# Expert-phase opening reworked: second-place gathers, expert windows, the late modulation row and its buffer

A Trainium2 kernel in raw Bass, reviewed for correctness before it was run.

## The reference

~~~python
import math
import jax
import jax.numpy as jnp
from jax import lax
import numpy as np
D_MODEL = 1024
BATCH = 1
SEQ = 256
DEPTH = 2
GRID_W = 64
CTX_LEN = 256
N_MIXERS = 2
N_ATTN_LAYERS = (DEPTH + 1) // 2
N_POOL_LAYERS = DEPTH // 2
N_MOD = 6
N_HEADS = 8
HEAD_DIM = 64
V_DIM = 2 * HEAD_DIM
ROPE_THETA = 10000.0
Q_BLOCK = 128
POOL_WINDOWS = (2, 4, 8, 16)
N_POOL_GROUPS = 4
POOL_GROUP_DIM = D_MODEL // N_POOL_GROUPS
N_EXPERTS = 32
N_EXPERT_GROUPS = 4
EXPERTS_PER_GROUP = N_EXPERTS // N_EXPERT_GROUPS
TOP_K = 2
D_EXPERT = D_MODEL // 2
MOE_BLOCK = 256
NORM_EPS = 1e-6
kernel_name = 'hybrid_diffattn_pool_moe_dit'
def rms_norm(x, gain):
    xf = x.astype(jnp.float32)
    y = xf * lax.rsqrt(jnp.mean(xf * xf, axis=-1, keepdims=True) + NORM_EPS)
    return (y * gain.astype(jnp.float32)).astype(x.dtype)
def modulate(h, shift, scale):
    return h * (1 + scale) + shift
def rope_2d_tables(n_tokens, dtype):
    rows = n_tokens // GRID_W
    row = jnp.repeat(jnp.arange(rows, dtype=jnp.float32), GRID_W)
    col = jnp.tile(jnp.arange(GRID_W, dtype=jnp.float32), rows)
    half = HEAD_DIM // 2
    inv_freq = ROPE_THETA ** (-jnp.arange(0, half, 2, dtype=jnp.float32) / half)
    ang_r = row[:, None] * inv_freq
    ang_c = col[:, None] * inv_freq
    ang = jnp.concatenate([ang_r, ang_r, ang_c, ang_c], axis=-1)
    return jnp.cos(ang).astype(dtype), jnp.sin(ang).astype(dtype)
def apply_rope_2d(x, cos, sin):
    x1, x2, x3, x4 = jnp.split(x, 4, axis=-1)
    rot = jnp.concatenate([-x2, x1, -x4, x3], axis=-1)
    return x * cos + rot * sin
def diff_attention(h, hc, w_in, w_out, q_gain, k_gain, lam, lam_init, sub_gain, cos, sin, ctx_out):
    B, L, D = h.shape
    C = hc.shape[1]
    def qk_heads(t, n):
        return t.reshape(B, n, N_HEADS, 2, HEAD_DIM).transpose(0, 2, 3, 1, 4)
    def v_heads(t, n):
        return t.reshape(B, n, N_HEADS, V_DIM).transpose(0, 2, 1, 3)
    q, k, v = jnp.split(h @ w_in, 3, axis=-1)
    q = apply_rope_2d(rms_norm(qk_heads(q, L), q_gain), cos, sin)
    k = apply_rope_2d(rms_norm(qk_heads(k, L), k_gain), cos, sin)
    v = v_heads(v, L)
    kc, vc = jnp.split(hc @ w_in[:, D:], 2, axis=-1)
    kc = rms_norm(qk_heads(kc, C), k_gain)
    vc = v_heads(vc, C)
    k_all = jnp.concatenate([k, kc], axis=3)
    v_all = jnp.concatenate([v, vc], axis=2)
    scale = HEAD_DIM ** -0.5
    def attend(q_blk, keys, vals):
        s = jnp.einsum('bhmqd,bhmkd->bhmqk', q_blk, keys).astype(jnp.float32) * scale
        p = jax.nn.softmax(s, axis=-1)
        w = (p[:, :, 0] - lam * p[:, :, 1]).astype(vals.dtype)
        return jnp.einsum('bhqk,bhkv->bhqv', w, vals)
    def finish(o):
        o = rms_norm(o, sub_gain) * (1 - lam_init)
        return o.reshape(o.shape[0], o.shape[1], N_HEADS * V_DIM) @ w_out
    n_blk = L // Q_BLOCK
    q_blocks = q.reshape(B, N_HEADS, 2, n_blk, Q_BLOCK, HEAD_DIM).transpose(3, 0, 1, 2, 4, 5)
    o = lax.map(lambda qb: attend(qb, k_all, v_all), q_blocks)
    y = finish(o.transpose(1, 0, 3, 2, 4).reshape(B, L, N_HEADS, V_DIM))
    yc = None
    if ctx_out:
        qc = rms_norm(qk_heads(hc @ w_in[:, :D], C), q_gain)
        yc = finish(attend(qc, kc, vc).transpose(0, 2, 1, 3))
    return y, yc
def pool_mixer(h, w_in, w_group, ch_scale, w_out):
    B, L, D = h.shape
    u = h @ w_in
    cs = jnp.concatenate([jnp.zeros((B, 1, D), jnp.float32),
                          jnp.cumsum(u.astype(jnp.float32), axis=1)], axis=1)
    t = jnp.arange(L)
    outs = []
    for g, win in enumerate(POOL_WINDOWS):
        sl = slice(g * POOL_GROUP_DIM, (g + 1) * POOL_GROUP_DIM)
        lo = jnp.maximum(t - win // 2, 0)
        hi = jnp.minimum(t + win // 2, L)
        cs_g = cs[:, :, sl]
        mean = (jnp.take(cs_g, hi, axis=1) - jnp.take(cs_g, lo, axis=1)) / (hi - lo).astype(jnp.float32)[None, :, None]
        d = (mean - u[:, :, sl].astype(jnp.float32)).astype(h.dtype)
        outs.append(d @ w_group[g])
    y = jnp.concatenate(outs, axis=-1) * ch_scale
    return y @ w_out
def route(h_flat, router_w, router_b):
    n = h_flat.shape[0]
    logits = (h_flat @ router_w).astype(jnp.float32) + router_b.astype(jnp.float32)
    probs = jax.nn.softmax(logits, axis=-1).reshape(n, N_EXPERT_GROUPS, EXPERTS_PER_GROUP)
    group_score = lax.top_k(probs, TOP_K)[0].sum(-1)
    g_sel = jnp.argmax(group_score, axis=-1)
    in_group = probs[jnp.arange(n), g_sel]
    vals, idx = lax.top_k(in_group, TOP_K)
    experts = g_sel[:, None] * EXPERTS_PER_GROUP + idx
    gates = vals / jnp.sum(vals, axis=-1, keepdims=True)
    return experts, gates
def moe(h_flat, router_w, router_b, w_gate, w_up, w_down):
    n, d = h_flat.shape
    experts, gates = route(h_flat, router_w, router_b)
    a = n * TOP_K
    flat_e = experts.reshape(-1)
    flat_tok = jnp.repeat(jnp.arange(n, dtype=jnp.int32), TOP_K)
    flat_gate = gates.reshape(-1)
    order = jnp.argsort(flat_e)
    sorted_e = flat_e[order]
    counts = jnp.bincount(flat_e, length=N_EXPERTS)
    padded = (counts + MOE_BLOCK - 1) // MOE_BLOCK * MOE_BLOCK
    start = jnp.cumsum(counts) - counts
    pad_end = jnp.cumsum(padded)
    pad_start = pad_end - padded
    dest = pad_start[sorted_e] + jnp.arange(a) - start[sorted_e]
    n_blocks = -(-a // MOE_BLOCK) + N_EXPERTS
    n_slots = n_blocks * MOE_BLOCK
    slot_tok = jnp.full((n_slots,), n, jnp.int32).at[dest].set(flat_tok[order])
    slot_gate = jnp.zeros((n_slots,), jnp.float32).at[dest].set(flat_gate[order])
    block_start = jnp.arange(n_blocks) * MOE_BLOCK
    block_e = jnp.minimum(jnp.sum(pad_end[None, :] <= block_start[:, None], axis=1), N_EXPERTS - 1)
    h_pad = jnp.concatenate([h_flat, jnp.zeros((1, d), h_flat.dtype)], axis=0)
    xs = h_pad[slot_tok].reshape(n_blocks, MOE_BLOCK, d)
    def expert_block(args):
        xb, e = args
        return (jax.nn.silu(xb @ w_gate[e]) * (xb @ w_up[e])) @ w_down[e]
    ys = lax.map(expert_block, (xs, block_e)).reshape(n_slots, d)
    ys = ys * slot_gate[:, None].astype(ys.dtype)
    return jax.ops.segment_sum(ys, slot_tok, num_segments=n + 1)[:n]
def setup_inputs(seed: int = 0) -> dict:
    key = jax.random.key(seed)
    ks = jax.random.split(key, 26)
    f32 = jnp.float32
    D = D_MODEL
    G = POOL_GROUP_DIM
    def nrm(k, shape, scale):
        return jax.random.normal(k, shape, f32) * scale
    return {
        'x': nrm(ks[0], (BATCH, SEQ, D), 1.0),
        'c': nrm(ks[1], (BATCH, D), 1.0),
        'ctx': nrm(ks[2], (BATCH, CTX_LEN, D), 1.0),
        'c_ctx': nrm(ks[3], (D,), 1.0),
        'ada_w': nrm(ks[4], (DEPTH, D, N_MOD * D), 0.5 * D ** -0.5),
        'ada_b': nrm(ks[5], (DEPTH, N_MOD * D), 0.01),
        'norm1_g': 1.0 + nrm(ks[6], (DEPTH, D), 0.05),
        'norm2_g': 1.0 + nrm(ks[7], (DEPTH, D), 0.05),
        'attn_w_in': nrm(ks[8], (N_ATTN_LAYERS, D, 3 * D), D ** -0.5),
        'attn_w_out': nrm(ks[9], (N_ATTN_LAYERS, N_HEADS * V_DIM, D), (N_HEADS * V_DIM) ** -0.5),
        'attn_q_gain': 1.0 + nrm(ks[10], (N_ATTN_LAYERS, HEAD_DIM), 0.05),
        'attn_k_gain': 1.0 + nrm(ks[11], (N_ATTN_LAYERS, HEAD_DIM), 0.05),
        'attn_lq1': nrm(ks[12], (N_ATTN_LAYERS, HEAD_DIM), 0.1),
        'attn_lk1': nrm(ks[13], (N_ATTN_LAYERS, HEAD_DIM), 0.1),
        'attn_lq2': nrm(ks[14], (N_ATTN_LAYERS, HEAD_DIM), 0.1),
        'attn_lk2': nrm(ks[15], (N_ATTN_LAYERS, HEAD_DIM), 0.1),
        'attn_sub_gain': 1.0 + nrm(ks[16], (N_ATTN_LAYERS, V_DIM), 0.05),
        'pool_w_in': nrm(ks[17], (N_POOL_LAYERS, D, D), D ** -0.5),
        'pool_w_group': nrm(ks[18], (N_POOL_LAYERS, N_POOL_GROUPS, G, G), G ** -0.5),
        'pool_scale': 1.0 + nrm(ks[19], (N_POOL_LAYERS, D), 0.1),
        'pool_w_out': nrm(ks[20], (N_POOL_LAYERS, D, D), D ** -0.5),
        'router_w': nrm(ks[21], (D, N_EXPERTS), D ** -0.5),
        'router_b': nrm(ks[22], (N_EXPERTS,), 0.01),
        'moe_w_gate': nrm(ks[23], (DEPTH, N_EXPERTS, D, D_EXPERT), D ** -0.5),
        'moe_w_up': nrm(ks[24], (DEPTH, N_EXPERTS, D, D_EXPERT), D ** -0.5),
        'moe_w_down': nrm(ks[25], (DEPTH, N_EXPERTS, D_EXPERT, D), D_EXPERT ** -0.5),
    }
def reference(x, c, ctx, c_ctx, ada_w, ada_b, norm1_g, norm2_g,
              attn_w_in, attn_w_out, attn_q_gain, attn_k_gain,
              attn_lq1, attn_lk1, attn_lq2, attn_lk2, attn_sub_gain,
              pool_w_in, pool_w_group, pool_scale, pool_w_out,
              router_w, router_b, moe_w_gate, moe_w_up, moe_w_down):
    B, L, D = x.shape
    cos, sin = rope_2d_tables(L, x.dtype)
    c_act = jax.nn.silu(c)
    cc_act = jax.nn.silu(c_ctx)
    for i in range(DEPTH):
        kind = i % N_MIXERS
        j = i // N_MIXERS
        update_ctx = any(l % N_MIXERS == 0 for l in range(i + 1, DEPTH))
        need_ctx_in = (kind == 0) or update_ctx
        mod = (c_act @ ada_w[i] + ada_b[i])[:, None, :]
        sh1, s1, g1, sh2, s2, g2 = jnp.split(mod, N_MOD, axis=-1)
        h = modulate(rms_norm(x, norm1_g[i]), sh1, s1)
        if need_ctx_in:
            mod_c = cc_act @ ada_w[i] + ada_b[i]
            csh1, cs1, cg1, csh2, cs2, cg2 = jnp.split(mod_c, N_MOD, axis=-1)
            hc = modulate(rms_norm(ctx, norm1_g[i]), csh1, cs1)
        if kind == 0:
            lam_init = 0.8 - 0.6 * math.exp(-0.3 * i)
            f32 = jnp.float32
            lam = (jnp.exp(jnp.sum(attn_lq1[j].astype(f32) * attn_lk1[j].astype(f32)))
                   - jnp.exp(jnp.sum(attn_lq2[j].astype(f32) * attn_lk2[j].astype(f32))) + lam_init)
            y, yc = diff_attention(h, hc, attn_w_in[j], attn_w_out[j], attn_q_gain[j], attn_k_gain[j],
                                   lam, lam_init, attn_sub_gain[j], cos, sin, update_ctx)
        else:
            y = pool_mixer(h, pool_w_in[j], pool_w_group[j], pool_scale[j], pool_w_out[j])
            yc = pool_mixer(hc, pool_w_in[j], pool_w_group[j], pool_scale[j], pool_w_out[j]) if update_ctx else None
        x = x + g1 * y
        h2 = modulate(rms_norm(x, norm2_g[i]), sh2, s2)
        if update_ctx:
            ctx = ctx + cg1 * yc
            h2c = modulate(rms_norm(ctx, norm2_g[i]), csh2, cs2)
            tokens = jnp.concatenate([h2.reshape(-1, D), h2c.reshape(-1, D)], axis=0)
            out = moe(tokens, router_w, router_b, moe_w_gate[i], moe_w_up[i], moe_w_down[i])
            x = x + g2 * out[:B * L].reshape(B, L, D)
            ctx = ctx + cg2 * out[B * L:].reshape(ctx.shape)
        else:
            out = moe(h2.reshape(-1, D), router_w, router_b, moe_w_gate[i], moe_w_up[i], moe_w_down[i])
            x = x + g2 * out.reshape(B, L, D)
    return x
_drawn_inputs = setup_inputs
def setup_inputs(seed=0):
    import zlib
    import numpy as np
    out = dict(_drawn_inputs(seed))
    spreads = {}
    factors = {'attn_q_gain': 5.665, 'attn_lq2': 8.0, 'router_b': 3.139}
    for name, (base, spread) in spreads.items():
        noise = np.random.default_rng([zlib.crc32(name.encode()), seed]).standard_normal(out[name].shape)
        drawn = base * np.exp(spread * noise) if base else spread * noise
        out[name] = jnp.asarray(drawn.astype(out[name].dtype))
    for name, factor in factors.items():
        out[name] = (out[name] * factor).astype(out[name].dtype)
    return out
~~~

## The kernel before

This version passed the check below.

Parts that the change does not touch are left out, as marked.

~~~python
import math
from contextlib import ExitStack
import numpy as np
import concourse.bass as bass
from concourse import mybir
F32 = mybir.dt.float32
BF16 = mybir.dt.bfloat16
F32R = mybir.dt.float32r
I32 = mybir.dt.int32
ALU = mybir.AluOpType
ACT = mybir.ActivationFunctionType
AX = mybir.AxisListType.X
P = 128
D = 1024
KC = D // P
SEQ = 256
NT = SEQ // P
HEADS, HD = 8, 64
EPS = 1e-6
LAM_INIT = 0.8 - 0.6 * math.exp(-0.3 * 0)
SCALE = HD ** -0.5
NE, NG, PER_G = 32, 4, 8
FF = 512
SLOTS = 64
OVER = (2 * SEQ) // (SLOTS + 1)
PAIR = 2 * SLOTS
BODY = 6
TURNS = NE // BODY
HALF = SEQ
WINDOWS = (2, 4, 8, 16)
POOL_ORDER = (6, 7, 4, 5, 2, 3, 0, 1)
PAD = max(WINDOWS) // 2
UP = SEQ + 2 * PAD
C_ID, C_TRI, C_ONES, C_SEL = 0, 128, 256, 384
C_IOTA = 512
C_STACK = C_IOTA + HALF
C_W4 = C_STACK + 32
C_W32 = C_W4 + 4
C_DELTA = C_W32 + 32
N_CONST = C_DELTA + 32
C_DIAG = N_CONST
N_CONST_D = C_DIAG + 16
V_C, V_N1, V_N2, V_PS, V_SUB, V_ADA = 0, 16, 32, 48, 56, 57
N_VEC = V_ADA + 64
R_QG, R_KG, R_LQ, R_RB = 0, 64, 128, 384
N_ROW = 416
OUT_SCALE = 1 - LAM_INIT
PE_BLOCKS = (0, 1, 9, 10)
ADA_AT = {1: 9, 3: 10}
UNIT_LOADS = ((0, 2, 9), (1, 3, 10), ("k", 4, 5, 6, 7))
LATE = (8, 11)
TURN = {i: n for n, i in enumerate((0, 1, 2, 3, 4, 5, 6, 7, 9, 10, 8, 11))}
COL_PARTS = (0, 1, 3, 4)
SPREAD_PARTS = (3, 4)
SPREAD_COLS = [V_N2, V_N2 + 8] + [V_ADA + 8 * (4 * l + q) for l in range(2) for q in (2, 3)]
# ... lines 56 to 79 left out
def program(nc, x_d, ctx_d, ada_w, ada_b, w_in, w_out, pool_in, pool_grp, pool_out, router_w,
            w_gate, w_up, w_down, vec_d, row_d, const_d, rope_d, inv_n_d, out_d):
    stack = ExitStack()
    with stack:
        def sb(name, n, dt=F32):
            return stack.enter_context(nc.sbuf_tensor(name, [P, n], dt))
        def sem(name):
            return stack.enter_context(nc.semaphore(name))
        ring = sb("ring", 36864)
        X = sb("X", 2048)
        with nc.sbuf_tensor("HI", [P, 2048], F32R) as HI, nc.sbuf_tensor("AFTER_HI", [P, 4096], F32), \
                nc.sbuf_tensor("LO", [P, 2048], F32R) as LO, nc.sbuf_tensor("AFTER_LO", [P, 1536], F32), \
                nc.sbuf_tensor("PICK", [P, 512], F32R) as PICK:
            pass
        KQH = sb("KQH", 10240)
        KT = KQH[:, 0:4096]
        QT = KQH[:, 4096:6144]
        HT = KQH[:, 6144:10240]
        TMP = sb("TMP", 2048)
# ... lines 99 to 106 left out
        PS = stack.enter_context(nc.psum_tensor("PS", [P, 8, 512], F32))
# ... lines 108 to 132 left out
        spread_l = ra[:, 0:768]
        probs = ring[:, work + 1024:work + 3072].rearrange("p (b m n) -> p b m n", b=2, m=2)
        wmix = ring[:, work + 3072:work + 4096].rearrange("p (b n) -> p b n", b=2)
        wT = ring[:, work + 4096:work + 5120].rearrange("p (b c n) -> p b c n", b=2, c=4)
        o_sb = ring[:, work + 5120:work + 6144].rearrange("p (b n) -> p b n", b=8)
        ctx_sb = TMP[:, :].rearrange("p (t d) -> p t d", t=NT)
        hT = HT[:, :].rearrange("p (k t) -> p k t", k=KC)
        oT = HT[:, 2048:4096].rearrange("p (h t) -> p h t", h=HEADS)
        h2T = HT[:, 2048:4096].rearrange("p (k t) -> p k t", k=KC)
        gate_row = [TMP[:, 0:1024], TMP[:, 1024:2048], HT[:, 0:1024], TMP[:, 1024:2048]]
        late_bias = [HT[:, 0:1024], HT[:, 1024:2048]]
        kT = KT[:, :].rearrange("p (h t) -> p h t", h=HEADS)
        qT = QT[:, :].rearrange("p (h t) -> p h t", h=HEADS)
        xa = KQH[:, 0:KC * (SEQ + 1)].rearrange("p (k n) -> p k n", k=KC)
        slot = [ring[:, 12288 * i:12288 * (i + 1)] for i in range(3)]
        gu_w = [s[:, 0:8192].rearrange("p (a k f) -> p a k f", k=KC, a=2) for s in slot]
        dn_w = [s[:, 8192:12288].rearrange("p (c n) -> p c n", c=4) for s in slot]
        dn_rows = [s[:, 8192:12288].rearrange("p (a b n) -> p a b n", a=2, b=2) for s in slot]
        xd0 = 2048
        dense = KQH[:, xd0:xd0 + 4096].rearrange("p (k n) -> p k n", k=KC)
        xhi = HI[:, :].rearrange("p (t d) -> p t d", t=NT)
        xlo = LO[:, :].rearrange("p (t d) -> p t d", t=NT)
        xw = [KT[:, 1024 * b:1024 * b + 512].rearrange("p (k n) -> p k n", k=KC) for b in range(2)]
        res_t = QT[:, 0:512]
        rw = rope_g[:, 0:256].rearrange("p (k e) -> p k e", k=KC)
        part_lg = QT[:, 1792:2048]
        rbias2 = rope_g[:, 256:288]
        x_cols = [x_sb[:, t, :].rearrange("p (q k) -> p k q", k=KC) for t in range(NT)]
        sg = HT[:, 2048:2304].rearrange("p (t n) -> p t n", t=NT)
        t_sb = HT[:, 2560:3072]
        silu_sb = HT[:, 3072:3328]
        h_sb = HT[:, 3328:3584]
        h_pairs = h_sb.rearrange("p (b q) -> p q b", b=2)
        picked = PICK[:, :].rearrange("p (t n) -> p t n", t=NT)
        part = [rope_g[:, 256 * a:256 * a + 256].rearrange("p (t n) -> p t n", t=NT) for a in range(2)]
        part_d = rope_g[:, :].rearrange("p (t n) -> p t n", t=NT)
        y_sb = TMP[:, 0:1024]
        route = sb("route", 20)
        pos, gate, pcur, dpos, dpos2 = (route[:, 4 * i:4 * i + 4] for i in range(5))
        first_slot = HT[:, 2304:2304 + NE + 8].bitcast(I32)
        mhalf = sb("mhalf", 16)
        def rt(i, n=64):
# ... lines 175 to 191 left out
        squares_out = HT[:, 2048:3072]
        inv_n = TMP[:, 0:1024].rearrange("p (g t) -> p g t", g=4)
        ss0, ms0 = stat[:, 0:4], stat[:, 4:8]
        ssn, msn = stat[:, 12:14], stat[:, 14:16]
# ... lines 196 to 199 left out
        def ust(b, i, n=1):
            return stat[:, 50 + 10 * b + i:50 + 10 * b + i + n]
        def inv_z(u, m, n=1):
            return stat[:, 2 * (u % 4) + m:2 * (u % 4) + m + n]
        oss, oms = stat[:, 18:34], stat[:, 34:50]
        def col(l, what):
            c = 32 * l + 8 * what
            return cols[:, c:c + 8]
        def gather_bank(half, k):
            b = (6, 7, 3, 2, 7, 3, 2, 6)[k] if half else 4 + k % 4
            return PS[:, b, 0:HALF]
        def score_bank(u):
            return 4 + 2 * (u % 2) if u < 7 else (6, 0, 4)[u % 3]
        def fin_bank(i):
            return 0
        def bias_col(i):
            l, p = divmod(i, 6)
            c = V_ADA + 8 * (4 * l + COL_PARTS.index(p))
            return vec[:, c:c + 8]
        const_in, rows_in, vec_in, x_in, ctx_in = (sem(n) for n in ("const_in", "rows_in", "vec_in", "x_in", "ctx_in"))
        rw_in, bias0_in, bias1_in = sem("rw_in"), sem("bias0_in"), sem("bias1_in")
        late_in = [sem(f"late_in_{half}") for half in range(2)]
        unit_in = [[sem(f"unit_in_{u}_{half}") for half in range(2)] for u in range(3)]
# ... lines 223 to 257 left out
        def _(sp):
            def rows_of(w, c0, n):
                return w.rearrange("(k p) n -> p k n", p=P)[:, :, c0:c0 + n]
            def load_expert(L, e, s, freed=False):
                for part in range(2):
                    if freed:
                        sp.wait_ge((L.gu_half, L.gu_done)[part], e - 2)
                    for a, w in enumerate((w_gate, w_up)):
                        sp.dma_start(gu_w[s][:, a, 4 * part:4 * part + 4, :],
# ... lines 267 to 314 left out
            L = layers[0]
# ... lines 316 to 320 left out
            sp.wait_ge(oT_ready, 4)
            sp.wait_ge(mod_used, 10)
            load_expert(L, 2, 2)
            sp.wait_ge(ada_acc, 13)
            sp.wait_ge(op_done, 4)
            load_expert(L, 1, 1)
            for L in layers:
# ... lines 328 to 332 left out
                if L.l == 0:
                    sp.wait_ge(L.gu_done, 30)
                    sp.wait_ge(L.dn_done, 30)
                    sp.dma_start(pool_w, rows_of(pool_in[0], 0, D)).then_inc(pin_in, 16)
                    sp.dma_start(grp_w, pool_grp[0].rearrange("g (i p) n -> p g i n", p=P)).then_inc(pin_in, 16)
                    sp.wait_ge(L.gu_done, 31)
                    sp.wait_ge(L.dn_done, 31)
                    sp.dma_start(pout_w, rows_of(pool_out[0], 0, D)).then_inc(pout_in, 16)
                sp.wait_ge(L.gu_done, NE)
                sp.wait_ge(L.dn_done, NE)
                sp.wait_ge(routed, L.l + 1)
                n_ov = sp.value_load(ov_info[0:1, OVER:OVER + 1], min_val=0, max_val=OVER)
                with sp.If(n_ov > 0):
                    with sp.Fori(0, OVER) as i:
                        with sp.If(i < n_ov):
                            sp.wait_ge(L.dn_done, NE + i)
                            e = sp.value_load(ov_info[0:1, bass.ds(i, 1)], min_val=0, max_val=NE - 1)
                            s = ov_slot[L.l]
                            sp.dma_start(gu_w[s][:, 0], w_gate[L.l, bass.ds(e, 1)].rearrange("o (p k) f -> p (o k) f", p=P)).then_inc(L.ov_in, 16)
                            sp.dma_start(gu_w[s][:, 1], w_up[L.l, bass.ds(e, 1)].rearrange("o (p k) f -> p (o k) f", p=P)).then_inc(L.ov_in, 16)
                            sp.dma_start(dn_rows[s], w_down[L.l, bass.ds(e, 1)].rearrange("o (a p b) n -> p (o a) b n", a=2, b=2)).then_inc(L.ov_in, 16)
                    sp.wait_ge(L.ov_acc, 1)
                if L.l == 0:
                    L1 = layers[1]
                    sp.wait_ge(L.acc_done, 4)
                    sp.dma_start(TMP[:, 0:1024], inv_n_d[0].partition_broadcast(P)).then_inc(invn_in, 16)
                    load_late(11, 0)
                    load_expert(L1, 0, L1.slot(0))
# ... lines 361 to 368 left out
        def _(pool):
            nc.gpsimd.memset(mhalf[:, :], -0.5).then_inc(minus_half, 1)
            pool.wait_ge(minus_half, 1)
            def inverse_root(n, ap):
                pool.wait_ge(ms_ready, n + 1)
                nc.gpsimd.tensor_tensor(ap, ap, mhalf[:, 0:ap.shape[1]], ALU.pow).then_inc(pow_done, 1)
            inverse_root(0, ms0[:, 0:2])
            inverse_root(1, ms0[:, 2:4])
            for n in range(6):
                inverse_root(2 + n, msk)
            for g in range(4):
                inverse_root(8 + g, oms[:, 4 * g:4 * g + 4])
            def windows(L):
                def first_of(e):
                    if isinstance(e, int):
                        return pool.value_load(first_slot[0:1, e:e + 1], min_val=0, max_val=SLOTS * e)
                    return pool.value_load(first_slot[0:1, bass.ds(e, 1)], min_val=0, max_val=2 * SEQ)
                def copy_window(slot0, b):
                    return nc.gpsimd.tensor_copy(xw[b], KQH[:, bass.ds(slot0 + xd0, 4096)].rearrange("p (k n) -> p k n", k=KC)[:, :, 0:SLOTS])
                def window(e, b):
                    return copy_window(first_of(e), b)
                pool.wait_ge(L.slots_known, 1)
                firsts = [first_of(e) for e in (1, 2, 3)]
                pool.wait_ge(L.xs_v, 4)
                pool.wait_ge(L.xs_a, 4)
                for e, slot0 in zip((1, 2, 3), firsts):
                    if e == 1:
                        pool.wait_ge(L.xg_done, 2 * KC - 4)
                    if e == 3:
                        pool.wait_ge(L.gu_done, 2)
                    copy_window(slot0, e % 2).then_inc(L.xw_ready, 1)
                pool.wait_ge(L.xs_v, 9)
                pool.wait_ge(L.xs_a, 8)
                with pool.Fori(0, (NE - 4) // 2) as it:
                    for c in range(2):
                        pool.wait_ge(L.gu_done, 2 * it + (3 + c))
                        window(2 * it + (4 + c), c).then_inc(L.xw_ready, 1)
                pool.wait_ge(routed, L.l + 1)
                n_ov = pool.value_load(ov_info[0:1, OVER:OVER + 1], min_val=0, max_val=OVER)
                with pool.If(n_ov > 0):
                    pool.wait_ge(L.gu_done, NE)
                    with pool.Fori(0, OVER) as i:
                        with pool.If(i < n_ov):
                            pool.wait_ge(L.dn_done, NE + i)
                            window(i + NE, 0).then_inc(L.ov_xw, 1)
            for t in range(NT):
                inverse_root(12 + t, msn[:, t:t + 1])
# ... lines 416 to 422 left out
        def _(pe):
            mm, tr = nc.tensor.matmul, nc.tensor.transpose
            def ada_mm(i, u):
                if i == 0:
                    pe.wait_ge(silu_c, 1)
                else:
                    pe.wait_ge(mod_used, TURN[i])
                for half in range(2):
                    pe.wait_ge(unit_in[u][half], 16 * UNIT_LOADS[u].index(i) + 16)
# ... lines 432 to 457 left out
            def fin_start(i):
                pe.wait_ge(ada_acc, 14 + 2 * LATE.index(i) if i in LATE else 2 * (i - 1))
                pe.wait_ge(mod_used, TURN[i])
            def fin_product(i, k):
                acc = acc_of.get(i, modraw)
# ... lines 463 to 474 left out
            def first_blocks(half):
                for i in range(2):
                    if half:
                        pe.wait_ge(mod_used, 1)
                    else:
                        pe.wait_ge(silu_c, 1)
# ... lines 481 to 549 left out
            def scores(u):
# ... lines 551 to 553 left out
                elif u == 7:
                    pe.wait_ge(mod_used, 10)
                else:
                    pe.wait_ge(exp_done, u - 1 if u < 9 else u - 2)
# ... lines 558 to 712 left out
            def combine(L, y, f, done=None):
                pe.wait_ge(L.y_v, y + f + 1)
                for t in range(NT):
                    ins = mm(bank(2 * t + f), t_sb[:, P * t:P * t + P], y_sb[:, 512 * f:512 * f + 512], start=False,
                             stop=done is not None, skip_group_check=True)
                    if done is not None:
                        ins.then_inc(done, 1)
            def second_places(L, k):
                for t in range(NT):
                    gather_high(1, k, t)
                    ins = gather_low(1, k, t)
                ins.then_inc(L.xg_done, 1)
            def turn_hidden(L, e, c, it):
                pe.wait_ge(L.h_ready, e + 1)
                if c % 2:
                    pe.wait_ge(L.sg_ready, 3 * it + (c // 2 + 1))
                transposes(sg if c % 2 else None).then_inc(L.tr_done, 1)
            def gate_up_first(L, e, c, it):
                pe.wait_ge(L.gu_in[L.slot(c)], (2 * it + c // 3) * 32 + 32)
                pe.wait_ge(L.xw_ready, e)
                gate_up(L.slot(c), xw[c % 2], range(4)).then_inc(L.gu_half, 1)
            def gate_up_second(L, e, c, it):
                pe.wait_ge(L.gu2_in[L.slot(c)], (2 * it + c // 3) * 32 + 32)
                gate_up(L.slot(c), xw[c % 2], range(4, KC)).then_inc(L.gu_done, 1)
            def down_product(L, e, c, it):
                pe.wait_ge(L.t_ready, e + 1)
                pe.wait_ge(L.dn_in[L.slot(c)], (2 * it + c // 3) * 16 + 16)
                pe.wait_ge(L.y_v, 2 * e)
                down(L.slot(c)).then_inc(L.dn_done, 1)
            def sum_and_next(L, e, c, it):
# ... lines 743 to 753 left out
            def experts(L):
# ... lines 755 to 764 left out
                for k in range(KC):
                    if k >= 4:
                        pe.wait_ge((L.xs_v, L.xs_a)[k % 2], (k - 4) // 2 + 1)
                        gather_high(0, k, 0)
                        gather_low(0, k, 0)
                        gather_high(0, k, 1)
                    gather_low(0, k, 1).then_inc(L.xg_done, 1)
                pe.wait_ge(L.gu_in[L.slot(0)], 32)
                pe.wait_ge(L.xs_v, 4)
                pe.wait_ge(L.xs_a, 4)
                gate_up(L.slot(0), dense, range(4)).then_inc(L.gu_half, 1)
                pe.wait_ge(L.gu2_in[L.slot(0)], 32)
                gate_up(L.slot(0), dense, range(4, KC)).then_inc(L.gu_done, 1)
                pe.wait_ge(L.picked, 4)
                for k in range(4):
                    if k == 3:
                        pe.wait_ge(L.slots_known, 1)
                    second_places(L, k)
                pe.wait_ge(L.h_ready, 1)
                transposes(None).then_inc(L.tr_done, 1)
                pe.wait_ge(L.t_ready, 1)
                pe.wait_ge(L.xs_v, 5)
                pe.wait_ge(L.dn_in[L.slot(0)], 16)
                down(L.slot(0)).then_inc(L.dn_done, 1)
                gate_up_first(L, 1, 1, 0)
                gate_up_second(L, 1, 1, 0)
                pe.wait_ge(L.xs_a, 5)
                second_places(L, 4)
                pe.wait_ge(L.xs_v, 6)
                second_places(L, 5)
                pe.wait_ge(L.xs_a, 6)
                second_places(L, 6)
                pe.wait_ge(L.y_v, 2)
                second_places(L, 7)
                turn_hidden(L, 1, 1, 0)
                pe.wait_ge(L.xs_a, 8)
                down_product(L, 1, 1, 0)
                pe.wait_ge(L.xs_v, 8)
                pe.wait_ge(mod_used, TURN[LATE[L.l]] + 1)
                add_zero(False)
                gate_up_first(L, 2, 2, 0)
                gate_up_second(L, 2, 2, 0)
                sum_and_next(L, 1, 1, 0)
                def pair(e, c, it, down_first=False):
                    turn_hidden(L, e, c, it)
                    if down_first:
                        down_product(L, e, c, it)
                    gate_up_first(L, e + 1, c + 1, it)
                    if not down_first:
                        down_product(L, e, c, it)
                    gate_up_second(L, e + 1, c + 1, it)
                    sum_and_next(L, e, c, it)
                with pe.Fori(0, TURNS - 1) as it:
                    for c in range(3, BODY + 3, 2):
                        pair(BODY * it + c, c, it)
# ... lines 820 to 827 left out
                with pe.If(n_ov > 0):
                    with pe.Fori(0, OVER) as i:
                        with pe.If(i < n_ov):
                            pe.wait_ge(L.ov_xw, i + 1)
                            pe.wait_ge(L.ov_in, 48 * i + 48)
                            gate_up(s, xw[0], range(KC)).then_inc(L.ov_pe, 1)
                            pe.wait_ge(L.ov_dve, 6 * i + 4)
                            transposes(sg).then_inc(L.ov_pe, 1)
# ... lines 836 to 883 left out
        def _(act):
            A = nc.scalar.activation
            act.dma_start(const[:, :], const_d[:, 0:N_CONST]).then_inc(const_in, 16)
            act.dma_start(diag, const_d[:, C_DIAG:C_DIAG + 16]).then_inc(const_in, 16)
            act.dma_start(rows, row_d[0].partition_broadcast(P)).then_inc(rows_in, 16)
            act.dma_start(rope_raw, rope_d.rearrange("p (a t d) -> p a t d", a=2, t=NT)).then_inc(rows_in, 16)
            act.wait_ge(vec_in, 16)
# ... lines 891 to 909 left out
            def mod_copy(i):
                n = PE_BLOCKS.index(i)
                if i >= 1:
                    act.wait_ge(mod_fin, TURN[i])
                for half in range(2):
                    act.wait_ge(mod_mm, 2 * n + half + 1)
                    nc.scalar.copy(modraw[:, 512 * half:512 * half + 512], bank(half)).then_inc(mod_raw, 1)
            first_copies(1)
            act.wait_ge(mod_used, 2)
            for k in range(KC):
                act.wait_ge(xt, KC + k + 1)
# ... lines 921 to 923 left out
            for g, p in ((0, 2), (1, 5)):
                act.dma_start(gate_row[g], ada_b[0, D * p:D * (p + 1)].partition_broadcast(P)).then_inc(bias0_in, 16)
            def kq_copy(m):
                act.wait_ge(kq_tr, m + 1)
# ... lines 928 to 954 left out
                else:
                    if n >= 1:
                        act.wait_ge(qn_ready, n)
                    nc.scalar.copy(raw, src).then_inc(proj_used, 1)
                    act.wait_ge(proj_used, n + 1)
                    nc.scalar.square(sq, raw).then_inc(sq_ready, 1)
                if 2 <= n <= 7:
                    kq_copy(n - 2)
            def load_bias(g, p):
                act.dma_start(late_bias[g][0:1, :], ada_b[1, D * p:D * (p + 1)].partition_broadcast(1)).then_inc(bias1_in, 16)
            load_bias(0, 2)
            def load_router():
                act.dma_start(rw, router_w.rearrange("(p k) e -> p k e", p=P)).then_inc(rw_in, 16)
            load_router()
            exponentials(1)
            def output_copy(u):
                act.wait_ge(pv_done, u + 1)
                if u == 0:
                    act.wait_ge(mod_fin, TURN[7] + 1)
                if u >= 8 and u % 4 == 0:
                    act.wait_ge(o_tr, u // 4 - 1)
# ... lines 976 to 995 left out
            act.wait_ge(oT_ready, 4)
            act.wait_ge(mod_used, 10)
            def square_tokens(n, t):
                act.wait_ge(x_upd, 4 * n + (t + 3 if n == 1 else 2 * t + 2))
# ... lines 1000 to 1002 left out
            def norm_part():
                for k in range(1, KC, 2):
                    act.wait_ge(nt_tr, k + 1)
                    A(xa[:, k, 0:SEQ], PS[:, 4 + k % 4, 0:256], ACT.Identity, scale=col(1, 0)[:, k:k + 1]).then_inc(h2_a, 1)
                for t in range(NT):
                    square_tokens(1, t)
                act.wait_ge(ssn_ready, 4)
            def route_part(L):
# ... lines 1011 to 1025 left out
                high_parts(1)
            def spread(L, half, k):
                act.wait_ge(L.xg_done, KC * half + k + 1)
                A(dense[:, k, HALF * half:HALF * half + HALF], gather_bank(half, k), ACT.Identity,
                  bias=col(L.l, 3)[:, k:k + 1], scale=col(L.l, 2)[:, k:k + 1]).then_inc(L.xs_a, 1)
            def experts(L):
                for k in range(1, KC, 2):
                    spread(L, 0, k)
                act.wait_ge(L.gu_done, 1)
                A(silu_sb, PS[:, 4, 0:256], ACT.Silu).then_inc(L.silu_done, 1)
                spread(L, 1, 1)
                spread(L, 1, 3)
                act.wait_ge(L.tr_done, 1)
                nc.scalar.copy(t_sb[:, 256:512], PS[:, 5, 256:512]).then_inc(L.t_ready, 1)
                def step(e, c, last=False, first=False):
                    if not first:
                        act.wait_ge(L.tr_done, e + 1)
                        a = 256 * (1 - c % 2)
                        nc.scalar.copy(t_sb[:, a:512], PS[:, 5, a:512]).then_inc(L.t_ready, 1)
                    else:
                        act.wait_ge(routed, L.l + 1)
                    if not last:
                        act.wait_ge(L.gu_done, e + 2)
                        act.wait_ge(L.h_ready, e + 1)
                        A(silu_sb, PS[:, 4, 0:256], ACT.Silu).then_inc(L.silu_done, 1)
                step(0, 0, first=True)
                spread(L, 1, 5)
                spread(L, 1, 7)
                with act.Fori(0, TURNS) as it:
                    for c in range(1, BODY + 1):
                        step(BODY * it + c, c)
                step(BODY * TURNS + 1, 1, last=True)
                act.wait_ge(routed, L.l + 1)
                n_ov = act.value_load(ov_info[0:1, OVER:OVER + 1], min_val=0, max_val=OVER)
                with act.If(n_ov > 0):
                    with act.Fori(0, OVER) as i:
                        with act.If(i < n_ov):
                            act.wait_ge(L.ov_pe, 2 * i + 1)
                            A(silu_sb, PS[:, 4, 0:256], ACT.Silu).then_inc(L.ov_act, 1)
                            act.wait_ge(L.ov_pe, 2 * i + 2)
                            nc.scalar.copy(t_sb, bank(5)).then_inc(L.ov_act, 1)
                    act.wait_ge(L.ov_acc, 1)
            route_part(layers[0])
            experts(layers[0])
            norm_part()
            load_router()
            load_bias(1, 5)
            for n, b in enumerate(POOL_ORDER):
                act.wait_ge(up_raw, n + 1)
                u = up[:, n % 2, PAD:PAD + SEQ]
                A(u, u, ACT.Identity, bias=shift_u[:, n:n + 1]).then_inc(up_ready, 1)
            for n, q in enumerate(POOL_ORDER):
                act.wait_ge(y1_done, n + 1)
                A(y1T[:, q, :], PS[:, 4 + n % 4, 0:256], ACT.Identity, scale=vec[:, V_PS + q:V_PS + q + 1]).then_inc(y1_ready, 1)
            route_part(layers[1])
            experts(layers[1])
# ... lines 1082 to 1087 left out
        def _(dve):
            V = nc.vector
# ... lines 1090 to 1126 left out
            V.reduce_sum(lam_s, lt, AX)
            def mod_use(i):
                l, p = divmod(i, 6)
                dve.wait_ge(mod_fin, TURN[i] + 1)
                if i:
                    dve.wait_ge(mod_used, TURN[i])
                if p not in COL_PARTS:
                    g = gate_row[2 * l + (p == 5)]
                    if l:
                        V.tensor_copy(g, bank(fin_bank(i), 2)).then_inc(mod_used, 1)
                    else:
                        dve.wait_ge(bias0_in, 32)
                        V.tensor_tensor(g, bank(fin_bank(i), 2), g, ALU.add).then_inc(mod_used, 1)
                    return
                parts = bank(0, 2).rearrange("p (k j m) -> p k j m", k=KC, j=4)
# ... lines 1142 to 1156 left out
                if q % 2:
                    link(ins)
                    v0 = (V_N1 if q == 1 else V_N2) + 8 * l
                    for m in range(who):
                        to = col(2 if m else l, (1, 0, 3, 2)[q])
                        ins = V.scalar_tensor_tensor(to, nt_tmp[:, 16 + 8 * m:24 + 8 * m], 1.0, vec[:, v0:v0 + 8], ALU.add, ALU.mult)
                ins.then_inc(mod_used, 1)
            def accumulate_late(i, part, weights):
                n = 2 * LATE.index(i) + part
                dve.wait_ge(late_in[part], 16 * LATE.index(i) + 16)
                for k in range(4):
                    c = weights[:, 4 * part + k:4 * part + k + 1]
                    if part == 0 and k == 0:
                        ins = V.tensor_scalar(acc_of[i], late_w[i, part][:, k, :], c, None, ALU.mult)
                    else:
                        ins = V.scalar_tensor_tensor(acc_of[i], late_w[i, part][:, k, :], c, acc_of[i], ALU.mult, ALU.add)
                    if k < 3 or part:
                        link(ins)
                if part:
                    late = LATE.index(i)
                    dve.wait_ge(bias1_in, 16 * late + 16)
                    ins = V.tensor_tensor(acc_of[i][0:1, :], acc_of[i][0:1, :], late_bias[late][0:1, :], ALU.add)
                ins.then_inc(ada_acc, 1)
                dve.wait_ge(ada_acc, 13 + n)
            def accumulate(i, u):
                acc = acc_of.get(i, modraw)
                if i == 3:
                    dve.wait_ge(h_x, 2 * KC)
                elif i == 7:
                    dve.wait_ge(kq_tr, 6)
                elif i >= 3:
                    dve.wait_ge(mod_fin, i if acc_of.get(i - 1, modraw) is acc else i - 1)
                for k in range(KC):
                    if k % 4 == 0:
# ... lines 1191 to 1201 left out
            def first_use(half):
# ... lines 1203 to 1213 left out
                for m in range(2):
                    ins = V.scalar_tensor_tensor(col(2 if m else 0, 0)[:, ks], nt_tmp[:, 16 + 4 * m:20 + 4 * m], 1.0,
                                                 vec[:, V_N1 + 4 * half:V_N1 + 4 * half + 4], ALU.add, ALU.mult)
                ins.then_inc(mod_used, 1)
                dve.wait_ge(mod_used, half + 1)
                for k in range(4 * half, 4 * half + 4):
                    V.tensor_scalar(hT[:, k, 0:256], hT[:, k, 0:256], col(0, 0)[:, k:k + 1], col(0, 1)[:, k:k + 1],
# ... lines 1221 to 1358 left out
            def norm_part():
                for k in range(0, KC, 2):
                    dve.wait_ge(nt_tr, k + 1)
                    V.tensor_scalar(xa[:, k, 0:SEQ], PS[:, 4 + k % 4, 0:256], col(1, 0)[:, k:k + 1], None, ALU.mult).then_inc(h2_v, 1)
                for t in range(NT):
                    mean_square(1, t)
# ... lines 1365 to 1367 left out
            def scaled_inputs(n):
# ... lines 1369 to 1372 left out
                V.tensor_tensor(up[:, n % 2, PAD:PAD + SEQ], PS[:, n % 4, 0:SEQ], root_row, ALU.mult)
                V.tensor_copy(shift_u[:, n:n + 1], PS[:, n % 4, SEQ:SEQ + 1]).then_inc(up_raw, 1)
            def norm_sums(L):
                n = 2 * L.l
# ... lines 1377 to 1455 left out
            def positions(L):
# ... lines 1457 to 1462 left out
                link(V.tensor_tensor(dstart, dcum, cnt, ALU.subtract))
                V.tensor_copy(first_slot[:, 0:NE], dstart).then_inc(L.slots_known, 1)
                V.scalar_tensor_tensor(t, row(C_IOTA, NE), float(SLOTS), ranks, ALU.mult, ALU.add)
                V.tensor_scalar(pd, ranks, SLOTS - 0.5, None, ALU.is_ge)
# ... lines 1467 to 1506 left out
            def choose(n, g, done, count, ready):
# ... lines 1508 to 1514 left out
                V.tensor_tensor(g, part[0][:, :, 0:n], part[1][:, :, 0:n], ALU.add).then_inc(ready, 1)
            def spread_v(L, half, k):
                dve.wait_ge(L.xg_done, KC * half + k + 1)
                V.tensor_scalar(dense[:, k, HALF * half:HALF * half + HALF], gather_bank(half, k),
                                col(L.l, 2)[:, k:k + 1], col(L.l, 3)[:, k:k + 1], ALU.mult, ALU.add).then_inc(L.xs_v, 1)
            def gated_outputs(L, second, f):
                g = gate_row[2 * L.l + 1]
                return V.tensor_tensor(y_sb[64 * second:64 * second + 64, 512 * f:512 * f + 512], PS[64 * f:64 * f + 64, 6, :],
                                       g[64 * f:64 * f + 64, 512 * f:512 * f + 512], ALU.mult)
            def experts(L):
# ... lines 1525 to 1527 left out
                for k in range(0, KC, 2):
                    spread_v(L, 0, k)
                dve.wait_ge(L.xg_done, KC)
                pick(L, dpos2)
                positions(L)
                choose(PAIR, sg, L.chosen, 1, L.sg_ready)
                overflow_tiles(L)
                def hidden(n):
                    dve.wait_ge(L.silu_done, n)
                    V.tensor_tensor(h_pairs, silu_sb.rearrange("p (q b) -> p q b", b=2),
                                    PS[:, 4, 256:512].rearrange("p (q b) -> p q b", b=2), ALU.mult).then_inc(L.h_ready, 1)
                spread_v(L, 1, 0)
                hidden(1)
                spread_v(L, 1, 2)
                overflow_slots(L)
                if L.l:
                    mod_use(LATE[L.l])
                    dve.wait_ge(mod_used, TURN[LATE[L.l]] + 1)
                def step(e, c, it, last=False):
                    if c % 2 and not last:
                        V.tensor_scalar(pcur, pcur, -float(PAIR), None, ALU.add).then_inc(L.chosen, 1)
                        g = 3 * it + c // 2
                        dve.wait_ge(L.chosen, 2 * g + 2)
                        dve.wait_ge(L.tr_done, e + 1)
                        choose(PAIR, sg, L.chosen, 2 * g + 3, L.sg_ready)
                    dve.wait_ge(L.dn_done, e + 1)
                    for f in range(2):
                        gated_outputs(L, c % 2, f).then_inc(L.y_v, 1)
                    if not last:
                        hidden(e + 2)
                step(0, 0, 0)
                for k in range(4, KC, 2):
                    spread_v(L, 1, k)
                dve.wait_ge(L.xg_done, 2 * KC)
                V.memset(HT[:, 0:SLOTS], 0.0).then_inc(L.xs_v, 1)
                dve.wait_ge(L.xs_v, 9)
                if L.l == 0:
                    mod_use(LATE[L.l])
                with dve.Fori(0, TURNS) as it:
                    for c in range(1, BODY + 1):
                        step(BODY * it + c, c, it)
                step(BODY * TURNS + 1, 1, TURNS, last=True)
                link(V.tensor_scalar(pcur, pos, -float(NE * SLOTS - SLOTS), None, ALU.add))
                link(V.memset(sg[:, :, SLOTS:PAIR], 0.0))
                n_ov = dve.value_load(ov_info[0:1, OVER:OVER + 1], min_val=0, max_val=OVER)
                with dve.If(n_ov > 0):
                    with dve.Fori(0, OVER) as i:
                        with dve.If(i < n_ov):
                            V.tensor_scalar(pcur, pcur, -float(SLOTS), None, ALU.add).then_inc(L.ov_dve, 1)
                            dve.wait_ge(L.ov_dve, 6 * i + 1)
                            choose(SLOTS, sg[:, :, 0:SLOTS], L.ov_dve, 6 * i + 2, L.ov_dve)
                            dve.wait_ge(L.ov_act, 2 * i + 1)
                            V.tensor_tensor(h_pairs, silu_sb.rearrange("p (q b) -> p q b", b=2),
# ... lines 1581 to 1595 left out
            for turn in range(4):
# ... lines 1597 to 1611 left out
                link(V.tensor_tensor(mean, cur[:, :, PAD:PAD + SEQ], inv_n[:, g].unsqueeze(1).broadcast_to([P, 2, SEQ]), ALU.mult))
                V.tensor_tensor(dT[:, 2 * g:2 * g + 2, :], mean, up[:, :, PAD:PAD + SEQ], ALU.subtract).then_inc(d_ready, 1)
            dve.wait_ge(d_ready, 4)
            router_columns(layers[1], 0)
# ... lines 1616 to 1622 left out
_DIRECT = ["x", "ctx", "ada_w", "ada_b", "attn_w_in", "attn_w_out", "pool_w_in", "pool_w_group", "pool_w_out",
           "router_w", "moe_w_gate", "moe_w_up", "moe_w_down"]
def kernel(**inputs):
# ... lines 1626 to 1639 left out
    args = [nc.dram_tensor(f"in_{n}", v.shape, mybir.dt.from_np(v.dtype), kind="ExternalInput").ap() for n, v in arrays.items()]
    out = nc.dram_tensor("out", (1, SEQ, D), F32, kind="ExternalOutput").ap()
# ... lines 1642 to 1645 left out
~~~

## The change

The opening of the mixture-of-experts phase is made uniform. All eight second-place gathers are issued before expert 0's down product, and every expert window is copied from a complete dense buffer into two adjacent 512-column buffers. Both layers apply the late modulation block at one point, after the gathers have released the low-half token storage. `gate_row[3]` can then live in HT beside `gate_row[2]`, and its bias is loaded straight into that row.

~~~diff
--- before.py
+++ after.py
@@ -138,10 +138,9 @@
         ctx_sb = TMP[:, :].rearrange("p (t d) -> p t d", t=NT)
         hT = HT[:, :].rearrange("p (k t) -> p k t", k=KC)
         oT = HT[:, 2048:4096].rearrange("p (h t) -> p h t", h=HEADS)
         h2T = HT[:, 2048:4096].rearrange("p (k t) -> p k t", k=KC)
-        gate_row = [TMP[:, 0:1024], TMP[:, 1024:2048], HT[:, 0:1024], TMP[:, 1024:2048]]
-        late_bias = [HT[:, 0:1024], HT[:, 1024:2048]]
+        gate_row = [TMP[:, 0:1024], TMP[:, 1024:2048], HT[:, 0:1024], HT[:, 1024:2048]]
         kT = KT[:, :].rearrange("p (h t) -> p h t", h=HEADS)
         qT = QT[:, :].rearrange("p (h t) -> p h t", h=HEADS)
         xa = KQH[:, 0:KC * (SEQ + 1)].rearrange("p (k n) -> p k n", k=KC)
         slot = [ring[:, 12288 * i:12288 * (i + 1)] for i in range(3)]
@@ -151,9 +150,9 @@
         xd0 = 2048
         dense = KQH[:, xd0:xd0 + 4096].rearrange("p (k n) -> p k n", k=KC)
         xhi = HI[:, :].rearrange("p (t d) -> p t d", t=NT)
         xlo = LO[:, :].rearrange("p (t d) -> p t d", t=NT)
-        xw = [KT[:, 1024 * b:1024 * b + 512].rearrange("p (k n) -> p k n", k=KC) for b in range(2)]
+        xw = [KT[:, 512 * b:512 * b + 512].rearrange("p (k n) -> p k n", k=KC) for b in range(2)]
         res_t = QT[:, 0:512]
         rw = rope_g[:, 0:256].rearrange("p (k e) -> p k e", k=KC)
         part_lg = QT[:, 1792:2048]
         rbias2 = rope_g[:, 256:288]
@@ -205,9 +204,9 @@
         def col(l, what):
             c = 32 * l + 8 * what
             return cols[:, c:c + 8]
         def gather_bank(half, k):
-            b = (6, 7, 3, 2, 7, 3, 2, 6)[k] if half else 4 + k % 4
+            b = (6, 7, 3, 2)[k % 4] if half else 4 + k % 4
             return PS[:, b, 0:HALF]
         def score_bank(u):
             return 4 + 2 * (u % 2) if u < 7 else (6, 0, 4)[u % 3]
         def fin_bank(i):
@@ -379,31 +378,26 @@
             for g in range(4):
                 inverse_root(8 + g, oms[:, 4 * g:4 * g + 4])
             def windows(L):
                 def first_of(e):
-                    if isinstance(e, int):
-                        return pool.value_load(first_slot[0:1, e:e + 1], min_val=0, max_val=SLOTS * e)
-                    return pool.value_load(first_slot[0:1, bass.ds(e, 1)], min_val=0, max_val=2 * SEQ)
+                    return pool.value_load(first_slot[0:1, e:e + 1] if isinstance(e, int) else first_slot[0:1, bass.ds(e, 1)],
+                                           min_val=0, max_val=2 * SEQ)
                 def copy_window(slot0, b):
                     return nc.gpsimd.tensor_copy(xw[b], KQH[:, bass.ds(slot0 + xd0, 4096)].rearrange("p (k n) -> p k n", k=KC)[:, :, 0:SLOTS])
                 def window(e, b):
                     return copy_window(first_of(e), b)
                 pool.wait_ge(L.slots_known, 1)
-                firsts = [first_of(e) for e in (1, 2, 3)]
-                pool.wait_ge(L.xs_v, 4)
-                pool.wait_ge(L.xs_a, 4)
-                for e, slot0 in zip((1, 2, 3), firsts):
-                    if e == 1:
-                        pool.wait_ge(L.xg_done, 2 * KC - 4)
-                    if e == 3:
-                        pool.wait_ge(L.gu_done, 2)
-                    copy_window(slot0, e % 2).then_inc(L.xw_ready, 1)
+                firsts = [first_of(e) for e in (1, 2)]
                 pool.wait_ge(L.xs_v, 9)
                 pool.wait_ge(L.xs_a, 8)
-                with pool.Fori(0, (NE - 4) // 2) as it:
+                for e, slot0 in zip((1, 2), firsts):
+                    copy_window(slot0, e % 2).then_inc(L.xw_ready, 1)
+                with pool.Fori(0, (NE - 3) // 2) as it:
                     for c in range(2):
-                        pool.wait_ge(L.gu_done, 2 * it + (3 + c))
-                        window(2 * it + (4 + c), c).then_inc(L.xw_ready, 1)
+                        pool.wait_ge(L.gu_done, 2 * it + (2 + c))
+                        window(2 * it + (3 + c), (3 + c) % 2).then_inc(L.xw_ready, 1)
+                pool.wait_ge(L.gu_done, NE - 2)
+                window(NE - 1, (NE - 1) % 2).then_inc(L.xw_ready, 1)
                 pool.wait_ge(routed, L.l + 1)
                 n_ov = pool.value_load(ov_info[0:1, OVER:OVER + 1], min_val=0, max_val=OVER)
                 with pool.If(n_ov > 0):
                     pool.wait_ge(L.gu_done, NE)
@@ -781,28 +775,22 @@
                         pe.wait_ge(L.slots_known, 1)
                     second_places(L, k)
                 pe.wait_ge(L.h_ready, 1)
                 transposes(None).then_inc(L.tr_done, 1)
+                for k in range(4, KC):
+                    pe.wait_ge((L.xs_v, L.xs_a)[k % 2], k // 2 + 3)
+                    second_places(L, k)
                 pe.wait_ge(L.t_ready, 1)
-                pe.wait_ge(L.xs_v, 5)
+                pe.wait_ge(L.xs_v, 7)
                 pe.wait_ge(L.dn_in[L.slot(0)], 16)
                 down(L.slot(0)).then_inc(L.dn_done, 1)
                 gate_up_first(L, 1, 1, 0)
                 gate_up_second(L, 1, 1, 0)
-                pe.wait_ge(L.xs_a, 5)
-                second_places(L, 4)
-                pe.wait_ge(L.xs_v, 6)
-                second_places(L, 5)
-                pe.wait_ge(L.xs_a, 6)
-                second_places(L, 6)
-                pe.wait_ge(L.y_v, 2)
-                second_places(L, 7)
-                turn_hidden(L, 1, 1, 0)
                 pe.wait_ge(L.xs_a, 8)
-                down_product(L, 1, 1, 0)
-                pe.wait_ge(L.xs_v, 8)
                 pe.wait_ge(mod_used, TURN[LATE[L.l]] + 1)
                 add_zero(False)
+                turn_hidden(L, 1, 1, 0)
+                down_product(L, 1, 1, 0)
                 gate_up_first(L, 2, 2, 0)
                 gate_up_second(L, 2, 2, 0)
                 sum_and_next(L, 1, 1, 0)
                 def pair(e, c, it, down_first=False):
@@ -960,10 +948,10 @@
                     nc.scalar.square(sq, raw).then_inc(sq_ready, 1)
                 if 2 <= n <= 7:
                     kq_copy(n - 2)
             def load_bias(g, p):
-                act.dma_start(late_bias[g][0:1, :], ada_b[1, D * p:D * (p + 1)].partition_broadcast(1)).then_inc(bias1_in, 16)
-            load_bias(0, 2)
+                act.dma_start(gate_row[g][0:1, :], ada_b[1, D * p:D * (p + 1)].partition_broadcast(1)).then_inc(bias1_in, 16)
+            load_bias(2, 2)
             def load_router():
                 act.dma_start(rw, router_w.rearrange("(p k) e -> p k e", p=P)).then_inc(rw_in, 16)
             load_router()
             exponentials(1)
@@ -1036,8 +1024,10 @@
                 spread(L, 1, 1)
                 spread(L, 1, 3)
                 act.wait_ge(L.tr_done, 1)
                 nc.scalar.copy(t_sb[:, 256:512], PS[:, 5, 256:512]).then_inc(L.t_ready, 1)
+                for k in range(5, KC, 2):
+                    spread(L, 1, k)
                 def step(e, c, last=False, first=False):
                     if not first:
                         act.wait_ge(L.tr_done, e + 1)
                         a = 256 * (1 - c % 2)
@@ -1048,10 +1038,8 @@
                         act.wait_ge(L.gu_done, e + 2)
                         act.wait_ge(L.h_ready, e + 1)
                         A(silu_sb, PS[:, 4, 0:256], ACT.Silu).then_inc(L.silu_done, 1)
                 step(0, 0, first=True)
-                spread(L, 1, 5)
-                spread(L, 1, 7)
                 with act.Fori(0, TURNS) as it:
                     for c in range(1, BODY + 1):
                         step(BODY * it + c, c)
                 step(BODY * TURNS + 1, 1, last=True)
@@ -1068,9 +1056,9 @@
             route_part(layers[0])
             experts(layers[0])
             norm_part()
             load_router()
-            load_bias(1, 5)
+            load_bias(3, 5)
             for n, b in enumerate(POOL_ORDER):
                 act.wait_ge(up_raw, n + 1)
                 u = up[:, n % 2, PAD:PAD + SEQ]
                 A(u, u, ACT.Identity, bias=shift_u[:, n:n + 1]).then_inc(up_ready, 1)
@@ -1174,9 +1162,9 @@
                         link(ins)
                 if part:
                     late = LATE.index(i)
                     dve.wait_ge(bias1_in, 16 * late + 16)
-                    ins = V.tensor_tensor(acc_of[i][0:1, :], acc_of[i][0:1, :], late_bias[late][0:1, :], ALU.add)
+                    ins = V.tensor_tensor(acc_of[i][0:1, :], acc_of[i][0:1, :], gate_row[2 + late][0:1, :], ALU.add)
                 ins.then_inc(ada_acc, 1)
                 dve.wait_ge(ada_acc, 13 + n)
             def accumulate(i, u):
                 acc = acc_of.get(i, modraw)
@@ -1537,13 +1525,15 @@
                     V.tensor_tensor(h_pairs, silu_sb.rearrange("p (q b) -> p q b", b=2),
                                     PS[:, 4, 256:512].rearrange("p (q b) -> p q b", b=2), ALU.mult).then_inc(L.h_ready, 1)
                 spread_v(L, 1, 0)
                 hidden(1)
-                spread_v(L, 1, 2)
+                for k in range(2, KC, 2):
+                    spread_v(L, 1, k)
                 overflow_slots(L)
-                if L.l:
-                    mod_use(LATE[L.l])
-                    dve.wait_ge(mod_used, TURN[LATE[L.l]] + 1)
+                dve.wait_ge(L.xg_done, 2 * KC)
+                V.memset(HT[:, 0:SLOTS], 0.0).then_inc(L.xs_v, 1)
+                dve.wait_ge(L.xs_v, 9)
+                mod_use(LATE[L.l])
                 def step(e, c, it, last=False):
                     if c % 2 and not last:
                         V.tensor_scalar(pcur, pcur, -float(PAIR), None, ALU.add).then_inc(L.chosen, 1)
                         g = 3 * it + c // 2
@@ -1555,15 +1545,8 @@
                         gated_outputs(L, c % 2, f).then_inc(L.y_v, 1)
                     if not last:
                         hidden(e + 2)
                 step(0, 0, 0)
-                for k in range(4, KC, 2):
-                    spread_v(L, 1, k)
-                dve.wait_ge(L.xg_done, 2 * KC)
-                V.memset(HT[:, 0:SLOTS], 0.0).then_inc(L.xs_v, 1)
-                dve.wait_ge(L.xs_v, 9)
-                if L.l == 0:
-                    mod_use(LATE[L.l])
                 with dve.Fori(0, TURNS) as it:
                     for c in range(1, BODY + 1):
                         step(BODY * it + c, c, it)
                 step(BODY * TURNS + 1, 1, TURNS, last=True)
~~~

## The check

The check is the build for the chip, then a run in the instruction-level simulator with its race detector on. The run must end, and the outputs must be finite and agree with the reference within bounds. The ways it can end:

A. it passes
B. a data race: two accesses to the same memory (SBUF, PSUM or DRAM) that nothing orders, a PSUM bank conflict among them
C. a semaphore race: a wait that different increments can meet, or an increment or clear that is not ordered with a wait and can change what the wait sees
D. deadlock or hang: instructions wait on each other for ever, whether the build finds the cycle, the simulator stops, or the run times out
E. NaN or inf turns up in an output or on the way
F. wrong values: finite, but they differ from the reference by more than the check allows
G. a read of memory that was never written or still holds another tile's data, or an access out of bounds
H. the build refuses the kernel: no space, an operand or instruction that the hardware rules do not allow, or a check of the builder such as low-precision accumulation
I. the chip stops the program with an error

## The review, before the run

**Storage aliasing.** The throwaway allocations put HI at KQH 0:2048, LO at KQH 6144:8192 (HT 0:2048) and PICK at HT 3584:4096.
- `xw` now covers KQH 0:1024, which lies inside `xhi`. Pool waits for `L.xs_v` 9. That increment is the memset, issued after `dve.wait_ge(L.xg_done, 2 * KC)`, so every gather has finished reading. Safe.
- `gate_row[2]` and `gate_row[3]` lie inside `xlo`. `mod_use` now follows the same wait. Safe against PE.
- `load_bias(2, 2)` and `load_bias(3, 5)` write the same bytes that `late_bias` named.

**Windows.**
- Increments of `xw_ready`: 2 + 2·14 + 1 = 31, matching experts 1 to 31.
- Expert e waits for `gu_done` at e−1, so expert e−2 has left the same-parity buffer: 3 waits for 2, 30 for 29, 31 for 30.
- The slice ends at most at 512 + 2048 + 4096 = 6656, below 10240.
- A window reaches HT 0:64 only when its start exceeds 448. Windows from expert 4 on wait for `gu_done` 3, after PE waited for `mod_used`. Experts 1 to 3 are not ordered behind layer 0's `mod_use`, but should start far lower.

**PSUM banks.**
- The second half uses banks 6, 7, 3, 2 twice.
- The waits before k = 4..7 are `xs_v` 5, `xs_a` 5, `xs_v` 6 and `xs_a` 6. Each is exactly the spread that empties the bank.
- `down(0)` writes bank 6 after `xs_v` 7, the k=4 spread.
- `add_zero` follows `xs_a` 8 and `mod_used`, and DVE raises the latter after its k=6 spread. Banks 2 and 3 are free.

**Deadlock.** PE needs `h_ready` 1, then the spreads. DVE needs `silu_done` 1 and `xg_done` up to 16. ACT copies `t_sb` before spreads 5 and 7. Pool needs `xs_v` 9, and PE first waits for Pool at expert 1. `mod_use` depends on the late product that layer 1 already consumed before `step(0, 0, 0)`. No cycle found.

**Least trusted place: DVE between `mod_use(LATE[L.l])` and `step(0, 0, 0)`.** In layer 1, i = 11, so l = 1 and p = 5. `mod_use` runs `V.tensor_copy(g, bank(fin_bank(i), 2)).then_inc(mod_used, 1)` and returns. That writes `gate_row[3]`.

`step(0, 0, 0)` skips the odd branch, executes `dve.wait_ge(L.dn_done, e + 1)`, and calls `gated_outputs`. Its `g = gate_row[2 * L.l + 1]` is the same `gate_row[3]`: rows 0:64 of columns 0:512, then rows 64:128 of columns 512:1024.

The old code had `dve.wait_ge(mod_used, TURN[LATE[L.l]] + 1)`, value 12, between the two. The new code has no wait on `mod_used` there.

`dn_done` 1 cannot stand in for it. PE raises it at `down(L.slot(0))`, before its own wait for `mod_used` 12 ahead of `add_zero`. At `down(0)` PE has seen only `xs_v` 7 from the nearby DVE work, and the `mod_use` write comes after `xs_v` 9.

Program order on one engine is not enough. The Trainium skill's VectorE page says a VectorE read after its own write is not made safe by the drain and needs a semaphore. The kernel treats it so elsewhere: `link(...)` on dependent operations, `dve.wait_ge(L.chosen, 2 * g + 2)` after the `pcur` update, and `dve.wait_ge(L.xs_v, 9)` after the memset.

Layer 0 is spared. `mod_use(8)` writes `gate_row[2]`, while `gated_outputs` reads `gate_row[1]`.

**Numerics and shapes.** The gather products, gates and sums are unchanged, and HT 0:64 is finite before a window can read it. If the copy does finish before the read, the values are right, so an ordering report is likelier than wrong numbers.

Chances: A 0.17, B 0.71, C 0.02, D 0.04, E 0.01, F 0.02, G 0.01, H 0.01, I 0.01.

Forecast: B

## The result

The version failed with a data race.

~~~text
RaceCondition: Single-core race (core 0)
READ(KQH) without proper synchronization with prior op WRITE(KQH) which is DVE instruction #742, but this READ is only synchronized with DVE instructions through #741.
Prior Instruction I-5276 : DVE TensorCopy wait:S[mod_used]>=11 out=[dt.float32@KQH_set+7168:[[10240, 128], [1, 1024]]] in=[dt.float32@PS_set:[[4096, 128], [1, 1024]]]  update:S[mod_used]++1
Current Instruction I-5278 : DVE TensorTensor wait:S[dn_done1]>=1 out=[dt.float32@TMP_set:[[2048, 64], [1, 512]]] in=[dt.float32@PS_set+3072:[[4096, 64], [1, 512]], dt.float32@KQH_set+7168:[[10240, 64], [1, 512]]] op=AluOpType.mult  update:S[y_v1]++1
~~~

## The repair

A later version passed the same check. Against the failing version:

~~~diff
--- before.py
+++ after.py
@@ -1527,18 +1527,19 @@
                 spread_v(L, 1, 0)
                 hidden(1)
                 for k in range(2, KC, 2):
                     spread_v(L, 1, k)
                 overflow_slots(L)
                 dve.wait_ge(L.xg_done, 2 * KC)
                 V.memset(HT[:, 0:SLOTS], 0.0).then_inc(L.xs_v, 1)
                 dve.wait_ge(L.xs_v, 9)
                 mod_use(LATE[L.l])
+                dve.wait_ge(mod_used, TURN[LATE[L.l]] + 1)
                 def step(e, c, it, last=False):
                     if c % 2 and not last:
                         V.tensor_scalar(pcur, pcur, -float(PAIR), None, ALU.add).then_inc(L.chosen, 1)
                         g = 3 * it + c // 2
                         dve.wait_ge(L.chosen, 2 * g + 2)
                         dve.wait_ge(L.tr_done, e + 1)
                         choose(PAIR, sg, L.chosen, 2 * g + 3, L.sg_ready)
                     dve.wait_ge(L.dn_done, e + 1)
                     for f in range(2):
~~~

## Why

**Cause.** The change collects the end of the second-place work and the late modulation block ahead of `step(0, 0, 0)`. In doing so it keeps `mod_use(LATE[L.l])` and drops the line that followed it in layer 1, `dve.wait_ge(mod_used, TURN[LATE[L.l]] + 1)`.

**The write.** In layer 1 the late block is 11, so `divmod(11, 6)` gives l = 1, p = 5. That value is not in `COL_PARTS`, so `mod_use` takes its early-return branch:

`V.tensor_copy(g, bank(fin_bank(i), 2)).then_inc(mod_used, 1)`

Here `g` is `gate_row[3]`, which the change places at `HT[:, 1024:2048]`. HT starts at KQH column 6144, so the row starts at 7168. `TURN[11]` is 11, so the copy waits for 11 and raises `mod_used` to 12. The prior instruction in the message matches: `KQH_set+7168`, 128 partitions by 1024, `S[mod_used]>=11`.

**The read.** `step(0, 0, 0)` skips its odd branch, waits for `dn_done` 1 and calls `gated_outputs`. With second = 0 and f = 0 it reads `PS[0:64, 6, :]`, at 6·512 = 3072, and `g[0:64, 0:512]` with `g = gate_row[2 * L.l + 1]`, again `gate_row[3]`. The current instruction shows those operands, the wait on `dn_done1` and the update of `y_v1`. The f = 1 product, rows 64:128 of columns 512:1024, has the same gap; only one report is shown.

**Why nothing orders them.** DVE does not wait for 12 after the copy. `dn_done` 1 does not carry that fact either. PE raises it at `down(L.slot(0))`, having waited for `xs_v` 7, the k = 4 spread. PE's own wait for `mod_used` 12 comes later in code order, just before `add_zero(False)`.

For this pair the checker gives no credit for program order on DVE. Its "through #741" fits the memset before the copy, whose `xs_v` 9 DVE did await; the message does not name #741, so that is an inference.

Later steps are covered. PE raises `dn_done` 2 after its wait for `mod_used`, so a DVE wait for 2 follows the copy.

**What did not cause it.** Before the change `gate_row[3]` lay in `TMP[:, 1024:2048]`, and the same copy preceded the same read. The wait under `if L.l:` ordered them. The move into HT changed the address in the report, not the hazard.

**Repair.** The only line shown is the restored `dve.wait_ge(mod_used, TURN[LATE[L.l]] + 1)` after `mod_use`. In layer 1 it waits for 12, the value that the copy's completion produces, so the read cannot start early. This is a real ordering, not a silencing. It adds no cycle of waits, since the awaited increment belongs to an earlier DVE instruction.

In layer 0 the line waits for 11 after `mod_use(8)` writes `gate_row[2]`. `gated_outputs` there reads `gate_row[1]`, so this hazard does not need it. Keeping the wait under `if L.l:` should also do; not run.

**Beyond the fault.** The repaired version keeps the rest of the change and passes, so the new window buffers, banks and counts pass the check with these inputs. It does not settle windows whose start would exceed 448 for experts 1 to 3.

## On a chip

Possibly: the Trainium skill's page "VectorE: DVE Perf Modes" reports that on trn2 a VectorE read straight after a VectorE write, with no semaphore, can see stale data, in one measured case the last columns written. The code makes harm here less certain, because the first product reads the head of the 1024-column row and the second follows an intervening operation. No chip run is shown.

## The review in hindsight

The review was right in both letter and place. The deciding step was to list what DVE waits for between `mod_use(LATE[L.l])` and the first `gated_outputs`, and to find only `dn_done` 1. It then asked what `dn_done` 1 proves: "PE raises it at `down(L.slot(0))`, before its own wait for `mod_used` 12 ahead of `add_zero`." Resolving both names to `gate_row[3]` in layer 1, and to different rows in layer 0, put the race in the layer that the message shows. It gave the semaphore value 12 and the f = 0 slice, rows 0:64 of columns 0:512. It also did not let program order on one engine stand as an ordering. No real flaw stands out.

## What to carry to other kernels

When a change moves a block of instructions, list the waits that stood around the old place and find, for each, the access it protected. A write and a later read of the same bytes on the same VectorE queue still need, between them, a wait that proves the write complete or an explicit drain; this checker demands it, and the VectorE skill page reports stale reads on trn2 between consecutive operations with no semaphore. When another engine's semaphore is offered as cover, find where that engine raises it and check that its own wait on the write comes earlier in code order. Do this once per layer, because the same name can resolve to a different buffer.
